# A change to a kernel

A Trainium2 kernel in Tile. Each change is traced through the code before it is run; then its result is given, and at the end why.

## The inputs

From the reference program:

~~~python
D_MODEL = 1024
BATCH = 1
SEQ = 2048
DEPTH = 1
DEC_BATCH = 8
DEC_SEQ = 4
PAST_LEN = 16384
PAGE_SIZE = 128
D_MIX = D_MODEL
GLA_HEADS = 4
GLA_DV = (D_MIX // 2) // GLA_HEADS
GLA_DK = GLA_DV // 2
GLA_KW = GLA_HEADS * GLA_DK
GLA_VW = GLA_HEADS * GLA_DV
GLA_GATE_RANK = 16
GLA_GATE_TAU = 16.0
SSD_INNER = D_MIX - GLA_VW
SSD_HEAD_DIM = 64
SSD_HEADS = SSD_INNER // SSD_HEAD_DIM
SSD_GROUPS = 2
SSD_STATE = 128
SSD_CONV = 4
SSD_CONV_CH = SSD_INNER + 2 * SSD_GROUPS * SSD_STATE
CHUNK = 64
MEM_LEN = 256
XA_HEADS = 4
XA_HEAD_DIM = D_MODEL // XA_HEADS
D_FF = -(-8 * D_MODEL // (3 * 256)) * 256
IN_SIZES = (GLA_KW, GLA_KW, GLA_VW, GLA_VW, GLA_GATE_RANK, SSD_INNER, SSD_CONV_CH, SSD_HEADS)
IN_COLS = sum(IN_SIZES)
EPS = 1e-6
kernel_name = 'hymba_gla_ssd_xmem_step'
~~~

The reference program's inputs, by name, type and shape:

~~~text
x_prompt: float32 [1, 2048, 1024]
x_sample: float32 [8, 4, 1024]
mem_prompt: float32 [1, 256, 1024]
state_gla: float32 [1, 8, 4, 64, 128]
state_ssm: float32 [1, 8, 8, 64, 128]
state_conv: float32 [1, 8, 3, 1024]
cache_mem_k: float32 [1, 8, 256, 4, 256]
cache_mem_v: float32 [1, 8, 256, 4, 256]
ln_mix_pre: float32 [1, 1024]
ln_mix_post: float32 [1, 1024]
w_in: float32 [1, 1024, 3096]
gla_gate_w2: float32 [1, 16, 256]
gla_gate_b: float32 [1, 256]
gla_norm_w: float32 [1, 128]
ssd_conv_w: float32 [1, 4, 1024]
ssd_conv_b: float32 [1, 1024]
ssd_dt_bias: float32 [1, 8]
ssd_A_log: float32 [1, 8]
ssd_D: float32 [1, 8]
ssd_norm_w: float32 [1, 512]
w_out: float32 [1, 1024, 1024]
ln_xa_pre: float32 [1, 1024]
ln_xa_post: float32 [1, 1024]
mem_norm_w: float32 [1, 1024]
w_xq: float32 [1, 1024, 1024]
w_xk: float32 [1, 1024, 1024]
w_xv: float32 [1, 1024, 1024]
w_xo: float32 [1, 1024, 1024]
ln_ffn_pre: float32 [1, 1024]
ln_ffn_post: float32 [1, 1024]
w_gate: float32 [1, 1024, 2816]
w_up: float32 [1, 1024, 2816]
w_down: float32 [1, 2816, 1024]
~~~

## The kernel

This version passes the check below. Parts that the changes do not touch are left out, as marked.

~~~python
from collections import deque
from contextlib import ExitStack
import numpy as np
import concourse.bass as bass
import concourse.tile as tile
from concourse import mybir
from concourse._compat import with_exitstack
from concourse.masks import make_identity
F32 = mybir.dt.float32
F32R = mybir.dt.float32r
I32 = mybir.dt.int32
# ... lines 12 to 17 stand in the diff
BT = 512
CH = 128
NS = 32
NR = 8
FF = 2816
FT = FF // P
EPS = 1e-6
MEM = 256
AHEAD = 40
COLS = dict(gmix=KT, gxa=KT, gff=KT, gmem=KT, gate_b=2, glaw=1, convw=32, convb=8, dtb=8, alog=8, Dh=8, D=4, ssd_w=4)
def f(ap):
    return ap.bitcast(F32)
@with_exitstack
def hymba_kernel(ctx: ExitStack, tc: tile.TileContext, a: dict, o: dict, dbg: dict | None = None):
# ... lines 32 to 36 left out
    const = ctx.enter_context(tc.tile_pool(name="const", bufs=1))
    sctx = ctx.enter_context(ExitStack())
    samp = sctx.enter_context(tc.tile_pool(name="samp", bufs=1, side="right"))
    small = ctx.enter_context(tc.tile_pool(name="small", bufs=4))
    wctx = ctx.enter_context(ExitStack())
    wp = wctx.enter_context(tc.tile_pool(name="wp", bufs=2))
# ... lines 43 to 45 left out
    def mxt():
        return mx.tile([P, 512], F32, name="mx")
    def acct():
        return acc.tile([P, 512], F32, name="acc")
    side, back = deque(), deque()
    def step(q):
        while q:
            try:
                next(q[0])
                return
            except StopIteration:
                q.popleft()
    def drain(q):
        while q:
            step(q)
    NJ = seq // 256
    mixT = tc.dram_tile([NJ, P, 2048], F32, name="mixT")
    def cload(name, shape, src, eng=None):
# ... lines 64 to 66 left out
    ident = const.tile([P, P], F32, name="ident")
# ... lines 68 to 81 left out
    gmix, gxa, gff, gmem, gate_b, glaw, convb, dtb, alog, Dh, Dw, ssdw = (
        cv[n] for n in ("gmix", "gxa", "gff", "gmem", "gate_b", "glaw", "convb", "dtb", "alog", "Dh", "D", "ssd_w"))
    convw = cv["convw"].rearrange("p (i j) -> p i j", j=4)
    last = [None]
    def wload(src, pieces=1, pool=None, raws=None):
        raw = (raws or wp).tile([P, 1024], F32, name="wraw", bufs=2)
        nc.sync.dma_start(out=raw, in_=src)
        hi, lo = ((pool or wp).tile([P, 1024], F32R, name=n, bufs=1 if pool else 3) for n in ("whi", "wlo"))
        w = 1024 // pieces
        with tc.high_priority(offset=AHEAD):
# ... lines 92 to 96 left out
    def three(ps, wh, wl, ah, al, start, stop, more=False):
        nc.tensor.matmul(ps, lhsT=wh, rhs=ah, start=start, stop=False, skip_group_check=more)
        nc.tensor.matmul(ps, lhsT=wh, rhs=al, start=False, stop=False, skip_group_check=more)
        nc.tensor.matmul(ps, lhsT=wl, rhs=ah, start=False, stop=stop, skip_group_check=more)
    def rstd_of(ss, n, width, rows=P, cols=1):
        ms = small.tile([P, 8], F32, name="ms")
        nc.vector.tensor_scalar(ms[:rows, :cols], ss, 1.0 / width, EPS, op0=ALU.mult, op1=ALU.add)
        rs = small.tile([P, 8], F32, name=n)
        nc.gpsimd.tensor_tensor(out=rs[:rows, :cols], in0=ms[:rows, :cols], in1=nhalf[:rows, :cols], op=ALU.pow)
        return rs
# ... lines 107 to 117 left out
        nc.scalar.activation(e, e, AF.Exp, scale=-1.0)
# ... lines 119 to 131 left out
        for j, ps in enumerate(pss):
            nc.scalar.activation(t[:, j], ps[:, 0:w], AF.Abs, bias=gate_b[:, j:j + 1])
            nc.vector.tensor_scalar(out[:, j], ps[:, 0:w], gate_b[:, j:j + 1], 0.0, op0=ALU.add, op1=ALU.min)
        nc.scalar.activation(t, t, AF.Exp, scale=-1.0)
        nc.scalar.activation(t, t, AF.Ln, bias=1.0)
# ... lines 137 to 145 left out
    pa1 = lctx.enter_context(tc.tile_pool(name="pa1", bufs=1, reuse_waits="tile"))
    actx = ExitStack()
    def right_pool(name):
        return actx.enter_context(tc.tile_pool(name=name, bufs=1, side="right", reuse_waits="tile"))
# ... lines 150 to 157 left out
    nxt = deque()
# ... lines 159 to 166 left out
            sss = small.tile([P, 8], F32, name="ss")
# ... lines 168 to 176 left out
        ss = small.tile([P, 8], F32, name="ss")
# ... lines 178 to 191 left out
        rs = rstd_of(ss[:, 0:4], "rs", D, cols=4)
        if has_s:
            nc.vector.tensor_copy(rcol[:, 0:4], rs[:, 0:4])
        ps = mxt()
# ... lines 196 to 211 left out
        sx = None
        if has_s:
            sx = pa1.tile([P, 8, NS], F32, name="sx")
# ... lines 215 to 223 left out
        for kt in range(KT):
# ... lines 225 to 244 left out
    for _ in tokens(0):
# ... lines 246 to 276 left out
    def memory():
      with ExitStack() as mctx:
        pm = mctx.enter_context(tc.tile_pool(name="pm", bufs=1, side="right"))
# ... lines 280 to 284 left out
        def load(q):
            r = mt_([P, 2, MEM], "memr", bufs=2)
            nc.scalar.dma_start(out=r, in_=a["memT"][q * 2 * P:(q + 1) * 2 * P].rearrange("(k p) m -> p k m", p=P))
            raws.append(r)
        def parts(q):
            r = raws[q]
            for k in range(2):
                kt = 2 * q + k
                nc.scalar.activation(mh[:, kt], r[:, k], AF.Copy, scale=gmem[:, kt:kt + 1])
                nc.vector.scalar_tensor_tensor(ml[:, kt], r[:, k], gmem[:, kt:kt + 1], f(mh)[:, kt], op0=ALU.mult, op1=ALU.subtract)
# ... lines 295 to 297 left out
        order = mctx.enter_context(ExitStack())
        order.enter_context(tc.issue_after(last[0].ins))
        ss = mt_([P, 2], "mss")
# ... lines 301 to 310 left out
        rs = rstd_of(ss[:, 0:2], "rs", D, cols=2)
        ps = mxt()
# ... lines 313 to 391 left out
    def block(b):
# ... lines 393 to 395 left out
        xh, xl, sx = xst.pop(b)
# ... lines 397 to 402 left out
        def pieces(pss):
            if has_s:
                return [(pss[0][:, 0:272], 0, 272, False), (pss[1][:, 0:240], 272, 512, False), (pss[1][:, 240:272], 0, 32, True)]
            return [(pss[0], 0, 512, False)]
# ... lines 407 to 454 left out
        for pp, lo, hi, of_s in fm_narrow(12):
# ... lines 456 to 462 left out
        drain(side)
# ... lines 464 to 499 left out
        bb = pa.tile([P, 4, BT], F32, name="bd")
# ... lines 501 to 561 left out
        drain(side)
# ... lines 563 to 565 left out
        if has_s:
            side.append(s_turn(s_z, psv, pa.tile([P, 512], F32, name="xdt")[:NS]))
            drain(back)
# ... lines 569 to 578 left out
        def turned(first, c, y):
            ps = mxt()
            for j in range(4):
                nc.tensor.transpose(ps[:, j * P:(j + 1) * P], y[:, j * P:(j + 1) * P], ident)
            if c % 2 == 0:
                mts[first] = pa2.tile([P, 2, 4, CH], F32, name="mt", bufs=2)
            m = mts[first][:, c % 2]
            if first:
                for j in range(4):
                    nc.scalar.activation(m[:, j], ps[:, j * P:(j + 1) * P], AF.Copy, scale=ssdw[:, j:j + 1])
            else:
                nc.scalar.activation(m, ps.rearrange("p (j t) -> p j t", t=CH), AF.Copy, scale=glaw)
            if c % 2 == 1:
                nc.scalar.dma_start(out=mixT[b * (NCH // 2) + c // 2].rearrange("p (h k t) -> p h k t", h=2, t=CH)[:, :, first:first + 4], in_=mts[first])
# ... lines 593 to 650 left out
            ss = small.tile([P, 8], F32, name="ss")
# ... lines 652 to 674 left out
        pg, psv = tm(1)
# ... lines 676 to 712 left out
        drain(side)
        if b + 1 < NB:
            drain(nxt)
# ... lines 716 to 755 left out
            ss = small.tile([P, 8], F32, name="ss")
# ... lines 757 to 770 left out
    drain(back)
# ... lines 772 to 781 left out
    hX = tc.dram_tile([seq, D], F32, name="hX")
    hXs = tc.dram_tile([NS, D], F32, name="hXs")
    sm2 = {}
    def sample_mixer():
      mixS, rsel, rmk = (sm2[n] for n in ("mixS", "rsel", "rmk"))
      with ExitStack() as mctx:
        pm = mctx.enter_context(tc.tile_pool(name="sm", bufs=1, side="right", reuse_waits="tile"))
# ... lines 789 to 1002 left out
            ss = small.tile([P, 8], F32, name="ss")
# ... lines 1004 to 1031 left out
    def residual(parts, ss, rows, xs, of=None):
        st = small.tile([P, 8], F32, name="st", bufs=2)
        nc.vector.tensor_tensor(st[:rows, 0:1], ss[:rows, 0:1], ss[:rows, 1:2], op=ALU.add)
        rs = rstd_of(st[:rows, 0:1], "rs", D, rows=rows)
        for m, x, s in zip(parts, xs, of or parts):
            nc.vector.scalar_tensor_tensor(m[:rows], s[:rows], rs[:rows, 0:1], x[:rows], op0=ALU.mult, op1=ALU.add)
# ... lines 1038 to 1041 left out
    half = lambda t: [t[:, 0:512], t[:, 512:1024]]
# ... lines 1043 to 1062 left out
        ps = mxt()
        for kt in range(KT):
# ... lines 1065 to 1073 left out
    def samples():
        nonlocal ps_
        yield from sample_mixer()
        with tc.tile_pool(name="ps", bufs=1, side="right", reuse_waits="tile") as ps_:
            for st in (s_mix, s_query, s_attend, s_out):
                yield from st()
    def s_mix():
        m = ps_.tile([NS, D], F32, name="s_h")
        ss = small.tile([P, 8], F32, name="s_sq", bufs=1)
# ... lines 1083 to 1087 left out
        ss = small.tile([P, 8], F32, name="ss")
        nc.scalar.activation(hn, m, AF.Square, accum_out=ss[:NS, 0:1])
        rs = rstd_of(ss[:NS, 0:1], "rs", D, rows=NS)
# ... lines 1091 to 1101 left out
    def s_attend():
        q = sv["qT"]
        psc = mxt()
        for r in range(NR):
            qm = ps_.tile([P, KT, NS], F32, name="sqm", bufs=1)
            nc.vector.tensor_tensor(qm, q, sm2["rmk"][:, r].rearrange("p s t -> p (s t)").unsqueeze(1).broadcast_to([P, KT, NS]), op=ALU.mult)
            for kt in range(KT):
                hd = kt // 2
# ... lines 1110 to 1116 left out
        nm = small.tile([P, 8], F32, name="nm")
        sm = small.tile([P, 8], F32, name="sm")
# ... lines 1119 to 1124 left out
        ps = mxt()
        for mt in range(2):
            nc.tensor.transpose(ps[:, mt * P:(mt + 1) * P], p[:, mt * P:(mt + 1) * P], ident)
        pT = ps_.tile([P, 8, NS], F32, name="spT", bufs=1)
# ... lines 1129 to 1144 left out
        ps = mxt()
# ... lines 1146 to 1153 left out
        ss = small.tile([P, 8], F32, name="s_sq", bufs=1)
# ... lines 1155 to 1162 left out
    accA = ctx.enter_context(tc.tile_pool(name="accA", bufs=2, space=PSUM))
    accB = ctx.enter_context(tc.tile_pool(name="accB", bufs=1, space=PSUM))
    accC = ctx.enter_context(tc.tile_pool(name="accC", bufs=1, space=PSUM))
    pf, praw, pst = (ctx.enter_context(tc.tile_pool(name=n, bufs=1, reuse_waits="tile")) for n in ("pf", "praw", "pst"))
    rctx, xctx = (ctx.enter_context(ExitStack()) for _ in range(2))
# ... lines 1168 to 1174 stand in the diff
        for g in list(posts):
            try:
                next(g)
            except StopIteration:
                posts.remove(g)
    NU = FT // 2
    xp = tc.dram_tile([7, NJ, P, 512], F32, name="xp")
    xps = tc.dram_tile([7, P, 2 * NS], F32, name="xps")
    xq = tc.dram_tile([NJ, P, 2048], F32, name="xq")
    pT = tc.dram_tile([NJ, P, 2048], F32, name="pT")
    aT = tc.dram_tile([NJ, P, NU, 512], F32, name="aT")
    wT = tc.dram_tile([4, P, NU, 512], F32, name="wT")
    yp = tc.dram_tile([NJ, P, 2048], F32, name="yp")
    BLOCKS = [list(range(j, min(j + 3, NJ))) for j in range(0, NJ, 3)]
    PARTS = [(0, 2), (2, 3), (5, 3), (8, 3)]
    AT = {"C11": 0, "C12": 1, "C21": 2, "C22": 3}
# ... lines 1191 to 1196 stand in the diff
        nc.vector.tensor_tensor(b(t, 1), b(b2, 1), b(t, 0), op=ALU.subtract)
        yield
        nc.vector.tensor_tensor(b(b2, 0), b(b2, 1), b(b2, 0), op=ALU.subtract)
        nc.vector.tensor_tensor(b(b1, 1), b(b1, 1), b(t, 1), op=ALU.subtract)
    def pieces(w, b1, b2, t, dst):
        def put(i, t, at):
            nc.gpsimd.dma_start(out=dst(i), in_=t[:, at * w:(at + 1) * w])
        put(0, b1, 0)
        put(1, b1, 1)
        put(5, b2, 1)
        for _ in sums(w, b1, b2, t):
            put(3, t, 0)
            put(2, t, 1)
            yield
        put(4, b2, 0)
        put(6, b1, 1)
    def sample_chunk():
# ... lines 1214 to 1232 stand in the diff
    def weight_sums(src, dst, u):
        b1, b2, t = (stage() for _ in range(3))
        for n, b in enumerate((b1, b2)):
            nc.sync.dma_start(out=b, in_=src(n))
        yield
        yield
        for _ in sums(512, b1, b2, t):
            nc.gpsimd.dma_start(out=dst[0][:, u], in_=t[:, 0:512])
            nc.gpsimd.dma_start(out=dst[1][:, u], in_=t[:, 512:1024])
            yield
# ... lines 1243 to 1329 stand in the diff
        srcs = [wd(0, 0), wd(0, 1), ts(1), ts(0), ts(2), wd(1, 1), ts(3)]
        def part(i, k0, k1):
# ... lines 1332 to 1341 stand in the diff
        ws = NS // 2 if blk == len(BLOCKS) - 1 else 0
        w = n * P + ws
        by = lambda r: r[:, 0:4 * w].rearrange("p (k w) -> p k w", w=w)
        def part(i, n0, n1):
# ... lines 1346 to 1412 stand in the diff
    def rows(j, m):
        return slice((2 * j + m) * P, (2 * j + m + 1) * P)
    def add_rows(t, src):
        nc.gpsimd.dma_start(out=t, in_=src, accum_op=ALU.add)
    def rstd_rows(ss):
        st = small.tile([P, 8], F32, name="sq3", bufs=4)
        nc.vector.tensor_tensor(st[:, 0:1], ss[:, 0:1], ss[:, 1:2], op=ALU.add)
        return rstd_of(st[:, 0:1], "rs", D)
    def scaled(y, rs, ga):
        nc.vector.scalar_tensor_tensor(y, y, rs[:, 0:1], ga, op0=ALU.mult, op1=ALU.mult)
    def pause(n):
# ... lines 1424 to 1434 stand in the diff
            if name in KEEP or name == "C21":
                nc.scalar.copy(t, ps)
            else:
                nc.vector.tensor_tensor(t, ps, t, op=ALU.add)
# ... lines 1439 to 1513 stand in the diff
            if i not in sg:
                sg[i] = pg.tile([P, 384], F32, name="sg", bufs=5)
            t = sg[i][:, 0:w]
            if name in KEEP:
                nc.scalar.copy(t, ps[:, 0:w])
            elif name == "C21":
# ... lines 1520 to 1526 stand in the diff
        js = BLOCKS[blk]
        n = len(js)
        og = pg.tile([P, 1536], F32, name="og")[:, 0:n * 512].rearrange("p (j q c) -> p j q c", q=4, c=P)
        by = lambda x: x[:, 0:n * P].rearrange("p (j c) -> p j c", c=P)
        def ev(name, ps):
            if name in KEEP:
                t = t3[KEEP[name]] = pg.tile([P, 384], F32, name="t", bufs=3)
                nc.scalar.copy(t[:, 0:w], ps[:, 0:w])
                return
            i = AT[name]
            s = sg[i]
            t = ps
            if name != "C21":
                t = t3[name]
                nc.vector.tensor_tensor(t[:, 0:w], ps[:, 0:w], t[:, 0:w], op=ALU.add)
            nc.vector.tensor_tensor(og[:, :, i], by(t), by(s), op=ALU.mult)
            if w > n * P:
                nc.vector.tensor_tensor(s_f[:, 2 * u + i // 2, i % 2], t[:, n * P:w], s[:, n * P:w], op=ALU.mult)
# ... lines 1545 to 1594 stand in the diff
        ss = small.tile([P, 8], F32, name="s_sq", bufs=1)
        ws = deque()
        def load(i):
            if i < 2 * FT:
                n, kt = divmod(i, FT)
                w = pd.tile([P, 512], F32, name="w", bufs=3)
                nc.sync.dma_start(out=w, in_=a["w_down"][n, kt // 2, :, (kt % 2) * 512:(kt % 2 + 1) * 512])
                ws.append(w)
# ... lines 1603 to 1605 left out
        for n in range(2):
            ps = mxt()
            for kt in range(FT):
                load(n * FT + kt + 2)
                g0 = (kt % 4) * 32
                nc.tensor.matmul(ps[g0:g0 + 32], lhsT=s_f[:, kt].rearrange("p h t -> p (h t)"), rhs=ws.popleft(),
                                 start=kt < 4, stop=kt >= FT - 4, tile_position=(0, g0))
# ... lines 1613 to 1632 stand in the diff
            return res_g(i)
# ... lines 1634 to 1647 stand in the diff
        rate[:] = RATES[kind]
        if kind == "o":
            gain_row(px, "ln_mix_post")
            for u in range(4):
                aux.append(weight_sums(lambda n, u=u: flat2(wqk)[n, u], wX[1], u))
        if kind == "s":
            for u in range(4):
                aux.append(weight_sums(lambda n, u=u: flat2(wvo)[n, u], wX[2], u))
        if kind == "v":
            gain_row(px, "ln_xa_post")
        if kind == "g":
            if i == 0:
                pg = fctx.enter_context(tc.tile_pool(name="pg", bufs=1, reuse_waits="tile"))
            for u in range(NU):
# ... lines 1662 to 1673 stand in the diff
        samp2 = ctx.enter_context(tc.tile_pool(name="samp2", bufs=1, side="right", reuse_waits="tile"))
        sm2["mixS"] = samp2.tile([P, 8, NS], F32, name="mixS")
        sm2["rsel"] = samp2.tile([NS, NR], F32, name="rsel")
        sm2["rmk"] = samp2.tile([P, NR, NR, 4], F32, name="rmk")
        s_f = samp2.tile([P, FT, 2, NS // 2], F32, name="s_f")
# ... lines 1679 to 1758 stand in the diff
def _tm(w):
    k, n = w.shape
    return np.ascontiguousarray(w.reshape(k // 256, 2, P, n // 512, 512).transpose(3, 0, 2, 1, 4)).reshape(n // 512, k // 256, P, 1024)
def _quads(w):
# ... lines 1763 to 1810 left out
def kernel(**inputs):
# ... lines 1812 to 1826 left out
    got = r.results[0]
    return tuple(np.ascontiguousarray(t) for t in unlay({n: got[f"out_{n}_dram"] for n in outs}, seq))
~~~

## The check

Each version is built for the chip and then run in the instruction-level simulator with its race detector on. The run must end, and the outputs must be finite and agree with the reference within bounds. A version can fail by a data race, a semaphore race, a deadlock, NaN or inf, wrong values, a read of memory that it has not written, or a refusal by the build. The simulator fills memory that was never written with NaN and refuses most reads of bytes that still belong to an earlier tile. Tile gives a tile its slot at its first write; tiles of one tag take their slots in the order in which the code first writes them, while other ready work may be reordered; a deadlock over slots is found when the kernel is built. The race detector takes semaphore waits and drains, with what follows from them, as order. Queue order serves between TensorE's matmuls and transposes, except in the row-tile case below; on another engine it does not order a compute instruction's write after an earlier compute instruction's read, whatever the distance. It also counts as data races, when nothing orders them, two engines on one PSUM bank and 32-partition quadrant, reads included; two matmuls from different row tiles of one tiling mode into one bank and quadrant; and two Pool instructions in which different Q7 cores both read or both write the same 16 partitions, the cores being counted from each operand's start partition. A wait on an engine's compute instruction covers its earlier compute instructions. Most reads of SBUF or PSUM bytes last written under another tensor's name are refused, padding included.

## Change 1, to the kernel above

~~~diff
--- before.py
+++ after.py
@@ -12,6 +12,7 @@
 AF = mybir.ActivationFunctionType
 ALU = mybir.AluOpType
 PSUM = bass.MemoryType.PSUM
+ENGINES = {getattr(mybir.EngineType, n) for n in ("PE", "DVE", "Activation", "Pool", "SP")}
 P = 128
 D = 1024
 KT = D // P
@@ -1168,7 +1169,6 @@
     rp = rctx.enter_context(tc.tile_pool(name="rx", bufs=1, reuse_waits="tile"))
     px = xctx.enter_context(tc.tile_pool(name="px", bufs=1, side="right", reuse_waits="tile"))
     RW = 2048
-    YB = 6
     pg = pd = samp2 = s_f = None
     posts = []
     def tick():
@@ -1191,6 +1191,21 @@
     KEEP = {"p0": "C11", "p2": "C12", "p3": "C22"}
     def stage():
         return pst.tile([P, 1024], F32, name="st", bufs=3)
+    chain, seen = {}, [None]
+    def pin(loose=False):
+        traced = nc.cur_bb.bb.instructions
+        k = len(traced)
+        new = []
+        while k and traced[k - 1] is not seen[0]:
+            k -= 1
+            new.append(traced[k])
+        for i in reversed(new):
+            if loose or i.engine not in ENGINES or not i.name.startswith("I-"):
+                continue
+            if i.engine in chain:
+                tc.add_manual_dep(i, chain[i.engine], mybir.DependencyInfo(mybir.DependencyClass.NoSync, mybir.DependencyReason.DATA), reason="order of issue")
+            chain[i.engine] = i.name
+        seen[0] = traced[len(traced) - 1]
     def sums(w, b1, b2, t):
         b = lambda t, i: t[:, i * w:(i + 1) * w]
         nc.vector.tensor_tensor(b(t, 0), b(b2, 0), b(b1, 0), op=ALU.subtract)
@@ -1214,19 +1229,25 @@
         cw = NS // 2
         w = 4 * cw
         t = [stage() for _ in range(3)]
+        hs = []
         for half in range(2):
-            h = pg.tile([P, D], F32, name="h")
+            h = pg.tile([P, D], F32, name="h", bufs=1)
             nc.sync.dma_start(out=h[:cw], in_=hXs[half * cw:(half + 1) * cw])
+            yield
+            yield
             ss = small.tile([P, 8], F32, name="ss")
             for n in range(2):
                 junk = mxt()
                 nc.scalar.activation(junk[:cw], h[:cw, n * 512:(n + 1) * 512], AF.Square, accum_out=ss[:cw, n:n + 1])
             nc.vector.tensor_tensor(ss[:cw, 2:3], ss[:cw, 0:1], ss[:cw, 1:2], op=ALU.add)
             rs = rstd_of(ss[:cw, 2:3], "rs", D, rows=cw)
+            yield
             nc.vector.tensor_scalar(h[:cw], h[:cw], rs[:cw, 0:1], None, op0=ALU.mult)
+            yield
             ps = mxt()
             for kt in range(KT):
                 nc.tensor.transpose(ps[:, kt * cw:(kt + 1) * cw], h[:cw, kt * P:(kt + 1) * P], ident[:cw, :cw])
+            yield
             nc.vector.tensor_tensor(t[half][:, 0:2 * w].rearrange("p (k t) -> p k t", t=cw), ps[:, 0:2 * w].rearrange("p (k t) -> p k t", t=cw),
                                     gff.unsqueeze(2).broadcast_to([P, KT, cw]), op=ALU.mult)
         yield from pieces(w, *t, lambda i: xps[i])
@@ -1243,87 +1264,91 @@
         nc.gpsimd.dma_start(out=dst[2][:, u], in_=b2[:, 0:512])
         nc.gpsimd.dma_start(out=dst[3][:, u], in_=b1[:, 512:1024])
         yield
-    def unit(got, src, n):
-        w = n * P
-        raw = praw.tile([P, 2048], F32, name="raw", bufs=2)
-        q = src(raw)
-        t = {}
-        def op(out, x, y, o):
-            t[out] = pf.tile([P, 512], F32, name="sum", bufs=2)[:, 0:w].rearrange("p (k c) -> p k c", c=P)
+    TURN = [0, 1, 3, 2, 5, 4, 6]
+    class Unit:
+        def __init__(self, src, n):
+            self.w = n * P
+            self.q = src(praw.tile([P, 2048], F32, name="raw", bufs=2))
+            self.t, self.got = {}, {}
+        def op(self, out, x, y, o):
+            t, q = self.t, self.q
+            t[out] = pf.tile([P, 512], F32, name="sum", bufs=2)[:, 0:self.w].rearrange("p (k c) -> p k c", c=P)
             x, y = (q[i] if isinstance(i, int) else t[i] for i in (x, y))
             nc.vector.tensor_tensor(t[out], x, y, op=o)
-        def parts(v):
+        def hi(self, i):
+            if i == 1:
+                self.op("S1", 2, 3, ALU.add)
+            if i == 3:
+                self.op("S2", "S1", 0, ALU.subtract)
+            if i == 2:
+                self.op("S4", 1, "S2", ALU.subtract)
+            if i == 5:
+                self.op("S3", 0, 2, ALU.subtract)
+            v = {0: self.q[0], 1: self.q[1], 6: self.q[3]}
+            v = v[i] if i in v else self.t[{3: "S1", 2: "S2", 5: "S4", 4: "S3"}[i]]
+            w = self.w
             s = pf.tile([P, 1024], F32R, name="s", bufs=4)
             hi, lo = s[:, 0:w], s[:, 512:512 + w]
             h3, l3 = (x.rearrange("p (k c) -> p k c", c=P) for x in (hi, lo))
             nc.scalar.activation(h3, v, AF.Copy)
-            nc.vector.tensor_tensor(l3, v, f(h3), op=ALU.subtract)
-            got.append((hi, lo))
-        yield
-        op("S1", 2, 3, ALU.add)
-        parts(q[0])
-        yield
-        op("S2", "S1", 0, ALU.subtract)
-        parts(q[1])
-        yield
-        parts(t["S2"])
-        yield
-        parts(t["S1"])
-        op("S4", 1, "S2", ALU.subtract)
-        yield
-        op("S3", 0, 2, ALU.subtract)
-        parts(t["S3"])
-        yield
-        parts(t["S4"])
-        yield
-        parts(q[3])
-        yield
-    def unit_x(got, src, j):
+            self.got[i] = hi, lo
+            return lambda: nc.vector.tensor_tensor(l3, v, f(h3), op=ALU.subtract)
+    def unit_x(src, j):
         def load(raw):
             nc.sync.dma_start(out=raw, in_=src[j])
             v = raw.rearrange("p (h u e t) -> p h u e t", h=2, e=2, t=P)
             return [v[:, i // 2, :, i % 2] for i in range(4)]
-        return unit(got, load, 4)
-    def unit_g(got, u, m):
+        return Unit(load, 4)
+    def unit_g(u, m):
         def load(raw):
             nc.sync.dma_start(out=raw, in_=a["w_gu"][m, u].rearrange("p q c -> p (q c)"))
             return [raw[:, i * 512:(i + 1) * 512].rearrange("p (k c) -> p k c", c=P) for i in range(4)]
-        return unit(got, load, 4)
-    def unit_d(got, p, j):
+        return Unit(load, 4)
+    def unit_d(p, j):
         u0, n = PARTS[p]
         def load(raw):
             r = raw[:, 0:n * 512]
             nc.sync.dma_start(out=r, in_=aT[j][:, u0:u0 + n].rearrange("p u c -> p (u c)"))
             v = r.rearrange("p (u e h t) -> p u e h t", e=2, h=2, t=P)
             return [v[:, :, i % 2, i // 2] for i in range(4)]
-        return unit(got, load, n)
-    res = [None] * 7
-    made = [0]
-    ring = [7, None]
-    def room():
-        k = made[0] % ring[0]
-        made[0] += 1
-        return (ring[1] if k == 7 else rp).tile([P, 2 * RW], F32R, name=f"r{k}")
-    def residents(loads):
-        flat = [(i, ld) for i in range(7) for ld in loads[i]]
-        q = deque()
-        def ld(k):
-            if k < len(flat):
-                q.append(flat[k][1](stage()))
-        for k in range(3):
-            ld(k)
-        yield
-        for k, (i, _) in enumerate(flat):
-            if k == 0 or flat[k - 1][0] != i:
-                r = room()
-                hi, lo = r[:, 0:RW], r[:, RW:2 * RW]
-            for v, at in q.popleft():
-                nc.scalar.activation(at(hi), v, AF.Copy)
-                nc.vector.tensor_tensor(at(lo), v, f(at(hi)), op=ALU.subtract)
-            ld(k + 3)
-            if k + 1 == len(flat) or flat[k + 1][0] != i:
-                res[i] = hi, lo
-                yield
+        return Unit(load, n)
+    made, ring = [0], [7, None]
+    inside, spent = {}, set()
+    class Pieces:
+        def __init__(self, k, loads):
+            self.k, self.at, self.full = k, {}, set()
+            self.flat = [(i, n + 1 == len(loads[i]), ld) for i in TURN for n, ld in enumerate(loads[i])]
+            self.n, self.lo, self.q = 0, None, deque()
+        def load(self):
+            n = self.n + len(self.q)
+            if n < len(self.flat):
+                self.q.append(self.flat[n][2](stage()))
+        def smaller(self):
+            if self.lo:
+                self.lo()
+                self.lo = None
+                i, end, _ = self.flat[self.n - 1]
+                if end:
+                    self.full.add(i)
+        def step(self):
+            self.smaller()
+            if self.n == len(self.flat):
+                return
+            i, _, _ = self.flat[self.n]
+            if i not in self.at:
+                k = made[0] % ring[0]
+                if k in inside and inside[k] not in spent:
+                    return
+                made[0] += 1
+                inside[k] = self.k, i
+                r = (ring[1] if k == 7 else rp).tile([P, 2 * RW], F32R, name=f"r{k}")
+                self.at[i] = r[:, 0:RW], r[:, RW:2 * RW]
+            v, at = self.q.popleft()
+            hi, l = (at(r) for r in self.at[i])
+            nc.scalar.activation(hi, v, AF.Copy)
+            self.lo = lambda: nc.vector.tensor_tensor(l, v, f(hi), op=ALU.subtract)
+            self.n += 1
+            self.load()
     def res_w(w, t, u0, n):
         wd = lambda h, e: w[h, u0:u0 + n, :, e * 512:(e + 1) * 512].rearrange("u p c -> p u c")
         ts = lambda i: t[i][:, u0:u0 + n]
@@ -1332,10 +1357,10 @@
             def load(t):
                 v = t[:, 0:(k1 - k0) * 512]
                 nc.sync.dma_start(out=v.rearrange("p (k c) -> p k c", c=512), in_=srcs[i][:, k0:k1])
-                return [(v, lambda r: r[:, k0 * 512:k1 * 512])]
+                return v, lambda r: r[:, k0 * 512:k1 * 512]
             return load
         cuts = [(0, 2), (2, n)] if n > 2 else [(0, n)]
-        return residents([[part(i, *c) for c in cuts] for i in range(7)]), 512
+        return [[part(i, *c) for c in cuts] for i in range(7)], 512
     def res_g(blk):
         js = BLOCKS[blk]
         n = len(js)
@@ -1346,67 +1371,18 @@
             def load(t):
                 v = t[:, 0:(n1 - n0) * 512]
                 nc.sync.dma_start(out=v.rearrange("p (j c) -> p j c", c=512), in_=xp[i, js[n0]:js[n0] + n1 - n0].rearrange("j p c -> p j c"))
-                return [(v.rearrange("p (j k c) -> p k j c", k=4, c=P), lambda r: by(r)[:, :, n0 * P:n1 * P].rearrange("p k (j c) -> p k j c", c=P))]
+                return v.rearrange("p (j k c) -> p k j c", k=4, c=P), lambda r: by(r)[:, :, n0 * P:n1 * P].rearrange("p k (j c) -> p k j c", c=P)
             return load
         def sample_part(i):
             def load(t):
                 v = t[:, 0:4 * ws]
                 nc.sync.dma_start(out=v, in_=xps[i])
-                return [(v.rearrange("p (k c) -> p k c", c=ws), lambda r: by(r)[:, :, n * P:w])]
+                return v.rearrange("p (k c) -> p k c", c=ws), lambda r: by(r)[:, :, n * P:w]
             return load
         cuts = [(0, 2), (2, n)] if n > 2 else [(0, n)]
-        return residents([[part(i, *c) for c in cuts] + ([sample_part(i)] if ws else []) for i in range(7)]), w
-    tail = [None]
-    rate, due = [0, 0], [0, 0]
-    aux = deque()
-    def group(got, n, w, ev, nxt_):
-        def product(ps, i, start, rs):
-            (sh, sl), (rh, rl) = got[i], rs[i]
-            for k in range(n):
-                ks, c = slice(k * P, (k + 1) * P), slice(k * w, (k + 1) * w)
-                three(ps[:, 0:w], sh[:, ks], sl[:, ks], rh[:, c], rl[:, c], start and k == 0, k == n - 1, not start)
-        def after():
-            for q in nxt_:
-                step(q)
-            tick()
-            for i, q in enumerate((back, aux)):
-                due[i] += rate[i]
-                while due[i] >= 10:
-                    due[i] -= 10
-                    step(q)
-        A = accA.tile([P, 512], F32, name="accA")
-        product(A, 0, True, res)
-        ev("p0", A)
-        after()
-        if tail[0]:
-            tail[0]()
-        B = accB.tile([P, 512], F32, name="accB")
-        product(B, 1, True, res)
-        ev("C11", B)
-        after()
-        product(A, 2, False, res)
-        ev("p2", A)
-        after()
-        C = accC.tile([P, 512], F32, name="accC")
-        product(C, 3, True, res)
-        ev("p3", C)
-        after()
-        product(A, 4, False, res)
-        ev("C22", A)
-        after()
-        product(C, 5, False, res)
-        ev("C12", C)
-        after()
-        mine = list(res)
-        def last(between=None):
-            product(A, 6, False, mine)
-            if between:
-                between()
-            ev("C21", A)
-            after()
-            tail[0] = None
-        tail[0] = last
+        return [[part(i, *c) for c in cuts] + ([sample_part(i)] if ws else []) for i in range(7)], w
     gain = {}
+    later = []
     def gain_row(pool, src):
         gain[src] = pool.tile([P, D], F32, name="ga")
         nc.sync.dma_start(out=gain[src], in_=a[src].broadcast_to([P, D]))
@@ -1424,11 +1400,11 @@
         for _ in range(n):
             yield
     def quads(j, post, squares):
-        y, ss = {}, {}
+        y, ss, both = {}, {}, {}
         def ev(name, ps):
             m, n = divmod(AT[KEEP.get(name, name)], 2)
             if m not in y:
-                y[m] = px.tile([P, D], F32, name="y", bufs=YB)
+                y[m] = px.tile([P, D], F32, name="y", bufs=4)
                 if squares:
                     ss[m] = small.tile([P, 8], F32, name="sq2", bufs=8)
             t = half(y[m])[n]
@@ -1439,75 +1415,78 @@
             if name in KEEP:
                 return
             if squares:
-                nc.scalar.activation(mxt() if name == "C22" else ps, t, AF.Square, accum_out=ss[m][:, n:n + 1])
+                later.append(lambda: nc.scalar.activation(mxt(), t, AF.Square, accum_out=ss[m][:, n:n + 1]))
             if name in ("C12", "C21"):
-                posts.append(post(j, m, y, ss))
+                posts.append(post(j, m, y[m], ss.get(m), both))
         return ev
-    def turned_to(src, dst, by=None):
+    def turned(u, by=None):
+        ps = [mxt(), mxt()]
+        for kt in range(KT):
+            nc.tensor.transpose(ps[kt // 4][:, kt % 4 * P:(kt % 4 + 1) * P], u[:, kt * P:(kt + 1) * P], ident)
         for n in range(2):
-            ps = mxt()
-            for kk in range(4):
-                kt = 4 * n + kk
-                nc.tensor.transpose(ps[:, kk * P:(kk + 1) * P], src[:, kt * P:(kt + 1) * P], ident)
-            d = half(dst)[n]
+            d = half(u)[n]
             if by is None:
-                nc.scalar.copy(d, ps)
+                nc.scalar.copy(d, ps[n])
             elif n == 0:
                 for kk in range(4):
-                    nc.scalar.activation(d[:, kk * P:(kk + 1) * P], ps[:, kk * P:(kk + 1) * P], AF.Copy, scale=by[:, kk:kk + 1])
+                    nc.scalar.activation(d[:, kk * P:(kk + 1) * P], ps[n][:, kk * P:(kk + 1) * P], AF.Copy, scale=by[:, kk:kk + 1])
             else:
-                nc.vector.tensor_tensor(d.rearrange("p (k t) -> p k t", t=P), ps.rearrange("p (k t) -> p k t", t=P),
+                nc.vector.tensor_tensor(d.rearrange("p (k t) -> p k t", t=P), ps[n].rearrange("p (k t) -> p k t", t=P),
                                         by[:, 4:8].unsqueeze(2).broadcast_to([P, 4, P]), op=ALU.mult)
     def after_rows(j, m, y, ss, ga, x):
+        yield
+        yield
         rs = rstd_rows(ss)
         yield
         scaled(y, rs, gain[ga])
         add_rows(y, x[rows(j, m)])
         yield from pause(4)
         nc.gpsimd.dma_start(out=hX[rows(j, m)], in_=y)
-        u = px.tile([P, D], F32, name="u", bufs=2)
+        u = px.tile([P, D], F32, name="u", bufs=4)
         s2 = small.tile([P, 8], F32, name="ss")
         nc.scalar.activation(u, y, AF.Square, accum_out=s2[:, 0:1])
+        yield
         rs = rstd_of(s2[:, 0:1], "rs", D)
         yield
         nc.scalar.activation(u, y, AF.Copy, scale=rs[:, 0:1])
         yield
-        yield
         return u
-    def after_mix(j, m, y, ss):
-        u = yield from after_rows(j, m, y[m], ss[m], "ln_mix_post", a["x"])
-        turned_to(u, y[m])
-        yield
-        nc.gpsimd.dma_start(out=xq[j][:, m * D:(m + 1) * D], in_=y[m])
-    def after_scores(j, m, y, _):
-        y = y[m]
+    def after_mix(j, m, y, ss, _):
+        u = yield from after_rows(j, m, y, ss, "ln_mix_post", a["x"])
+        turned(u)
+        yield
+        nc.gpsimd.dma_start(out=xq[j][:, m * D:(m + 1) * D], in_=u)
+    def after_scores(j, m, y, *_):
         yv = y.rearrange("p (h m) -> p h m", m=MEM)
         sm = small.tile([P, 8], F32, name="sm")
         nm = small.tile([P, 8], F32, name="nm")
+        yield
         nc.vector.tensor_reduce(nm[:, 0:4], yv, axis=mybir.AxisListType.X, op=ALU.max, negate=True)
-        yield
-        for hd in range(4):
-            nc.scalar.activation(yv[:, hd], yv[:, hd], AF.Exp, bias=nm[:, hd:hd + 1], accum_out=sm[:, hd:hd + 1])
+        for h0 in (0, 2):
+            yield
+            for hd in (h0, h0 + 1):
+                nc.scalar.activation(yv[:, hd], yv[:, hd], AF.Exp, bias=nm[:, hd:hd + 1], accum_out=sm[:, hd:hd + 1])
         yield
         nc.vector.reciprocal(sm[:, 0:4], sm[:, 0:4])
-        u = px.tile([P, D], F32, name="u", bufs=2)
-        for hd in range(4):
+        u = px.tile([P, D], F32, name="u", bufs=4)
+        for hd in (1, 3, 0, 2):
             t = u[:, hd * MEM:(hd + 1) * MEM]
             if hd % 2:
+                nc.vector.tensor_scalar(t, yv[:, hd], sm[:, hd:hd + 1], None, op0=ALU.mult)
+            else:
                 nc.scalar.activation(t, yv[:, hd], AF.Copy, scale=sm[:, hd:hd + 1])
-            else:
-                nc.vector.tensor_scalar(t, yv[:, hd], sm[:, hd:hd + 1], None, op0=ALU.mult)
-        yield
-        yield
-        turned_to(u, y)
-        yield
-        nc.gpsimd.dma_start(out=pT[j][:, m * D:(m + 1) * D], in_=y)
-    def after_values(j, m, y, ss):
-        u = yield from after_rows(j, m, y[m], ss[m], "ln_xa_post", hX)
-        turned_to(u, y[m], gff)
+        yield
+        yield
+        turned(u)
+        yield
+        nc.gpsimd.dma_start(out=pT[j][:, m * D:(m + 1) * D], in_=u)
+    def after_values(j, m, y, ss, both):
+        u = yield from after_rows(j, m, y, ss, "ln_xa_post", hX)
+        turned(u, gff)
+        both[m] = u
         if m:
             yield
-            yield from pieces(512, y[0], y[1], px.tile([P, D], F32, name="u", bufs=2), lambda i: xp[i, j])
+            yield from pieces(512, both[0], u, stage(), lambda i: xp[i, j])
     def evac_gate(sg, w):
         def ev(name, ps):
             i = AT[KEEP.get(name, name)]
@@ -1520,7 +1499,7 @@
                 nc.scalar.activation(t, ps[:, 0:w], AF.Silu)
             else:
                 nc.vector.tensor_tensor(t, ps[:, 0:w], t, op=ALU.add)
-                nc.scalar.activation(t, t, AF.Silu)
+                later.append(lambda: nc.scalar.activation(t, t, AF.Silu))
         return ev
     def evac_up(sg, w, blk, u):
         t3 = {}
@@ -1545,50 +1524,48 @@
             if name == "C21":
                 nc.gpsimd.dma_start(out=aT[js[0]:js[0] + n, :, u].rearrange("j p c -> p j c"), in_=og.rearrange("p j q c -> p j (q c)"))
         return ev
-    def after_last(j, m, y):
+    def after_down(j, m, y):
         add_rows(y, yp[j][:, m * D:(m + 1) * D])
-        yield from pause(5)
+        yield from pause(6)
         ss = small.tile([P, 8], F32, name="sq2", bufs=8)
         for n in range(2):
             nc.scalar.activation(mxt(), half(y)[n], AF.Square, accum_out=ss[:, n:n + 1])
+        yield
         rs = rstd_rows(ss)
         yield
         scaled(y, rs, gain["ln_ffn_post"])
         add_rows(y, hX[rows(j, m)])
         yield from pause(5)
         nc.gpsimd.dma_start(out=o["y"][rows(j, m)], in_=y)
-    def evac_d(p, j):
-        y = pd.tile([P, 2048], F32, name="y", bufs=4)
+    def evac_d(p, j, z, h):
+        y = {}
         final = p == len(PARTS) - 1
-        last = final and j == NJ - 1
-        if last:
-            ss = [small.tile([P, 8], F32, name="sq2", bufs=8) for _ in range(2)]
-            hs = pd.tile([P, 2048], F32, name="y", bufs=4)
-            nc.sync.dma_start(out=y, in_=yp[j])
-            nc.sync.dma_start(out=hs.rearrange("p (m c) -> p m c", m=2), in_=hX[2 * j * P:(2 * j + 2) * P].rearrange("(m p) c -> p m c", p=P))
+        ss = [small.tile([P, 8], F32, name="sq2", bufs=8) for _ in range(2)] if z else None
         def ev(name, ps):
-            i = AT[KEEP.get(name, name)]
-            t = y[:, i * 512:(i + 1) * 512]
-            if not last and (name in KEEP or name == "C21"):
-                nc.scalar.copy(t, ps)
+            m, n = divmod(AT[KEEP.get(name, name)], 2)
+            if m not in y:
+                y[m] = pd.tile([P, D], F32, name="y", bufs=7)
+            t = half(y[m])[n]
+            if name in KEEP or name == "C21":
+                if z:
+                    nc.vector.tensor_tensor(t, ps, half(z[m])[n], op=ALU.add)
+                else:
+                    nc.scalar.copy(t, ps)
             else:
                 nc.vector.tensor_tensor(t, ps, t, op=ALU.add)
             if name in KEEP:
                 return
-            if last:
-                m, n = divmod(i, 2)
+            if z:
                 nc.scalar.activation(mxt() if name == "C22" else ps, t, AF.Square, accum_out=ss[m][:, n:n + 1])
                 nc.vector.tensor_tensor(t, t, half(gain["ln_ffn_post"])[n], op=ALU.mult)
-                if name in ("C12", "C21"):
-                    r = y[:, m * D:(m + 1) * D]
-                    residual([r], ss[m], P, [hs[:, m * D:(m + 1) * D]])
-                    nc.sync.dma_start(out=o["y"][rows(j, m)], in_=r)
-            elif final:
-                if name in ("C12", "C21"):
-                    m = i // 2
-                    posts.append(after_last(j, m, y[:, m * D:(m + 1) * D]))
-            elif name == "C21":
-                nc.gpsimd.dma_start(out=yp[j], in_=y, **(dict(accum_op=ALU.add) if p else {}))
+            if name in ("C12", "C21"):
+                if z:
+                    residual([y[m]], ss[m], P, [h[m]])
+                    nc.sync.dma_start(out=o["y"][rows(j, m)], in_=y[m])
+                elif final:
+                    posts.append(after_down(j, m, y[m]))
+                else:
+                    nc.gpsimd.dma_start(out=yp[j][:, m * D:(m + 1) * D], in_=y[m], **(dict(accum_op=ALU.add) if p else {}))
         return ev
     def samples_down():
         m = pd.tile([P, D], F32, name="m")[:NS]
@@ -1613,20 +1590,29 @@
                 yield
             t = m[:, n * 512:(n + 1) * 512]
             fold(t, ps)
+            yield
             nc.scalar.activation(ps[:NS], t, AF.Square, accum_out=ss[:NS, n:n + 1])
+            yield
             nc.vector.tensor_tensor(t, t, half(gain["ln_ffn_post"])[n][:NS], op=ALU.mult)
             yield
-        h = pd.tile([P, 2048], F32, name="y", bufs=4)[:NS, 0:D]
+        h = pd.tile([P, D], F32, name="y", bufs=7)[:NS]
         nc.sync.dma_start(out=h, in_=hXs)
         yield
+        yield
         residual([m], ss, NS, [h])
+        yield
         nc.sync.dma_start(out=o["ys"], in_=m[:NS])
         yield
     passes = [(kind, 0, list(range(NJ))) for kind in "osv"]
     passes += [("g", b, [(u, m) for u in range(NU) for m in range(2)]) for b in range(len(BLOCKS))]
     passes += [("d", p, list(range(NJ))) for p in range(len(PARTS))]
-    RATES = {"o": (0, 4), "s": (0, 4), "v": (0, 0), "g": (4, 4), "d": (0, 2)}
+    RATES = {"o": (0, 4), "s": (0, 4), "v": (0, 0), "g": (4, 4), "d": (0, 4)}
+    rate, due = [0, 0], [0, 0]
+    aux = deque()
     flat2 = lambda w: w.rearrange("n u p k c -> n u p (k c)")
+    work = [(k, g, len(gs) - n) for k, (_, _, gs) in enumerate(passes) for n, g in enumerate(gs)]
+    begins = [n == 0 or work[n - 1][0] != k for n, (k, _, _) in enumerate(work)]
+    XG, GD = 3, 3 + len(BLOCKS)
     def stays(k):
         kind, i, _ = passes[k]
         if kind == "g":
@@ -1634,14 +1620,12 @@
         if kind == "d":
             return res_w(a["w_down"], wT, *PARTS[i])
         return res_w(*{"o": (a["w_out"], wX[0]), "s": (flat2(wqk), wX[1]), "v": (flat2(wvo), wX[2])}[kind], 0, 4)
-    def unit_of(k, g):
-        got = []
-        kind, i, _ = passes[k]
-        if kind == "g":
-            return got, deque([unit_g(got, *g)])
-        if kind == "d":
-            return got, deque([unit_d(got, i, g)])
-        return got, deque([unit_x(got, {"o": mixT, "s": xq, "v": pT}[kind], g)])
+    units = {}
+    def load_unit(n):
+        if n < len(work):
+            k, g, _ = work[n]
+            kind, i, _ = passes[k]
+            units[n] = unit_g(*g) if kind == "g" else unit_d(i, g) if kind == "d" else unit_x({"o": mixT, "s": xq, "v": pT}[kind], g)
     def enter(k):
         nonlocal pg, pd
         kind, i, _ = passes[k]
@@ -1662,12 +1646,12 @@
                 if u % (len(BLOCKS) - 1) == i:
                     aux.append(weight_sums(lambda n, u=u: a["w_down"][n, u], wT, u))
         if kind == "d" and i == 0:
-            tail[0]()
             fctx.close()
             pd = ctx.enter_context(tc.tile_pool(name="pd", bufs=1, reuse_waits="tile"))
             gain_row(pd, "ln_ffn_post")
             aux.append(samples_down())
             ring[:] = 8, pd
+            made[0] = 7
     def leave_attention():
         nonlocal samp2, s_f
         xctx.close()
@@ -1679,80 +1663,133 @@
         back.append(samples())
     def before_loads(k):
         kind, i, _ = passes[k]
-        drain(aux)
+        if kind != "d":
+            drain(aux)
         if kind == "g" and i + 2 == len(BLOCKS):
+            pin()
             drain(back)
+            pin(True)
             drain(deque([sample_chunk()]))
-    fctx = ctx.enter_context(ExitStack())
-    work = [(k, g, len(gs) - n) for k, (_, _, gs) in enumerate(passes) for n, g in enumerate(gs)]
-    XG = 3
-    loads, width = stays(0)
-    ready = deque([loads])
-    got, first = unit_of(*work[0][:2])
-    while first or ready:
-        step(ready)
-        step(first)
-    nxt = unit_of(*work[1][:2])
-    step(nxt[1])
     def change_rooms():
         nonlocal rp, RW
         rctx.close()
         RW = 1536
         made[0] = 0
+        inside.clear()
         rp = ctx.enter_context(tc.tile_pool(name="rf", bufs=1, reuse_waits="tile"))
+    order = []
+    for n, (k, _, _) in enumerate(work):
+        first = [(n, 0)]
+        if n:
+            first.insert(0 if begins[n] and k in (XG, GD) else 1, (n - 1, 6))
+        order += first + [(n, i) for i in TURN[1:6]]
+    order.append((len(work) - 1, 6))
+    NAMES = {0: "p0", 1: "C11", 2: "p2", 3: "p3", 4: "C22", 5: "C12", 6: "C21"}
+    fctx = ctx.enter_context(ExitStack())
+    seen[0] = nc.cur_bb.bb.instructions[len(nc.cur_bb.bb.instructions) - 1]
+    ahead_ = 4
+    lo = [None]
+    def part(e):
+        if lo[0]:
+            lo[0]()
+            lo[0] = None
+        if e < len(order):
+            n, i = order[e]
+            lo[0] = units[n].hi(i)
+            if i == 6:
+                load_unit(n + 2)
+    def pieces_of(k):
+        loads, width[k] = stays(k)
+        p = Pieces(k, loads)
         for _ in range(3):
-            step(ready)
-    evs = {}
-    for n, (k, g, left) in enumerate(work):
-        kind, i, gs = passes[k]
-        if k == XG and left == len(gs):
-            tail[0](change_rooms)
-            while ready:
-                step(ready)
-        if left == len(gs):
-            enter(k)
-        w = width
-        after_ = unit_of(*work[n + 2][:2]) if n + 2 < len(work) else None
-        todo = [nxt[1]] if nxt else []
-        if left == 2 and kind != "d":
-            before_loads(k)
-        if k + 1 < len(passes):
-            if left == 2:
-                loads, width_ = stays(k + 1)
-                ready = deque([loads])
-                step(ready)
-            if left == 1:
-                width = width_
-                if k + 1 != XG:
-                    todo.append(ready)
-        if kind == "g":
-            u, m = g
-            if m == 0:
-                sg = {}
-                ev = evac_gate(sg, w)
+            p.load()
+        return p
+    width = {}
+    now, coming = pieces_of(0), None
+    load_unit(0)
+    load_unit(1)
+    for e in range(ahead_):
+        now.step()
+        now.step()
+        part(e)
+    evs, banks, held = {}, {}, {}
+    z = h = None
+    for e, (n, i) in enumerate(order):
+        k, g, left = work[n]
+        kind, b, gs = passes[k]
+        if i == 0:
+            cur = n
+            if begins[n]:
+                if coming:
+                    now, coming = coming, None
+                enter(k)
+            held[n] = now
+            w = width[k]
+            if kind == "g":
+                if g[1] == 0:
+                    sg = {}
+                evs[n] = evac_gate(sg, w) if g[1] == 0 else evac_up(sg, w, b, g[0])
+            elif kind == "d":
+                if n + 1 == len(work):
+                    z, h = [stage(), stage()], [stage(), pd.tile([P, D], F32, name="m")]
+                    for m in range(2):
+                        nc.sync.dma_start(out=z[m], in_=yp[g][:, m * D:(m + 1) * D])
+                        nc.sync.dma_start(out=h[m], in_=hX[rows(g, m)])
+                evs[n] = evac_d(b, g, z, h)
             else:
-                ev = evac_up(sg, w, i, u)
-            group(got, 4, w, ev, todo)
-        elif kind == "d":
-            ev = evs.pop(n) if n in evs else evac_d(i, g)
-            if n + 1 < len(work):
-                evs[n + 1] = evac_d(passes[work[n + 1][0]][1], work[n + 1][1])
-            group(got, PARTS[i][1], 512, ev, todo)
-        else:
-            ev = quads(g, *{"o": (after_mix, "ln_mix_post"), "s": (after_scores, None), "v": (after_values, "ln_xa_post")}[kind])
-            group(got, 4, 512, ev, todo)
+                evs[n] = quads(g, *{"o": (after_mix, True), "s": (after_scores, False), "v": (after_values, True)}[kind])
+            if left == 2 and k + 1 < len(passes):
+                before_loads(k)
+                coming = pieces_of(k + 1)
+        nt = PARTS[b][1] if kind == "d" else 4
+        w = width[k]
+        if i == 0:
+            banks[n, "A"] = accA.tile([P, 512], F32, name="accA")
+        if i == 1:
+            banks[n, "B"] = accB.tile([P, 512], F32, name="accB")
+        if i == 3:
+            banks[n, "C"] = accC.tile([P, 512], F32, name="accC")
+        ps = banks[n, {1: "B", 3: "C", 5: "C"}.get(i, "A")]
+        while i not in held[n].full:
+            held[n].step()
+        (sh, sl), (rh, rl) = units[n].got[i], held[n].at[i]
+        start = i in (0, 1, 3)
+        for kt in range(nt):
+            ks, c = slice(kt * P, (kt + 1) * P), slice(kt * w, (kt + 1) * w)
+            three(ps[:, 0:w], sh[:, ks], sl[:, ks], rh[:, c], rl[:, c], start and kt == 0, kt == nt - 1, not start)
+        if i == 6 and n + 1 < len(work) and begins[n + 1] and k + 1 == XG:
+            change_rooms()
+            for _ in range(4):
+                coming.step()
+        if left == 1:
+            spent.add((k, i))
+        evs[n](NAMES[i], ps)
+        todo, later[:] = list(later), []
+        for fn in todo:
+            fn()
+        part(e + ahead_)
+        p = coming if work[cur][2] == 1 and work[cur][0] + 1 != XG else now if begins[cur] else None
+        if p:
+            p.step()
+            if k == XG and begins[cur]:
+                p.step()
+        tick()
+        due[1] += rate[1]
+        while due[1] >= 10:
+            due[1] -= 10
+            step(aux)
+        pin()
+        due[0] += rate[0]
+        while due[0] >= 10:
+            due[0] -= 10
+            step(back)
+        pin(True)
         if samp2 is None and k == XG and not posts:
             leave_attention()
-        if nxt:
-            drain(nxt[1])
-            got = nxt[0]
-        if after_:
-            step(after_[1])
-        nxt = after_
-    tail[0]()
     while posts:
         tick()
     drain(aux)
+    pin()
 def _fm(w):
     k, n = w.shape
     return np.ascontiguousarray(w.reshape(k // P, P, n // P, P).transpose(2, 1, 0, 3)).reshape(n // P, P, k)
~~~

### Trace

1. Hunks in order.
- Constants: adds `ENGINES`. `YB` goes.
- `pin`: chains traced instructions per engine with NoSync edges; `chain`, `seen`.
- `sample_chunk`: more yields, `h` with `bufs=1`, unused `hs`.
- `Unit` replaces `unit`: order `TURN`, tags "raw" (2), "sum" (2), "s" (4); the low part becomes a deferred closure.
- `Pieces` replaces `residents`: tag "st" (3), rooms `r{k}` guarded by `inside`/`spent`.
- `res_w`/`res_g`: return load lists.
- `group` and `tail` go; `later` added.
- `quads`, `turned`, `after_*`: "y" 4, "u" 4; the transposed result goes back into `u`; `after_values` takes `stage()` for its `t`.
- `evac_gate`: Silu deferred. `evac_d`: "y" is [P, 1024] × 7; the last unit uses `z`, `h` from `stage()` and "m".
- `samples_down`: yields. `RATES["d"]` is (0, 4).
- `enter`, `before_loads`, `change_rooms`, and a new main loop over `order` with `ahead_ = 4`.

2. Product order. `TURN` is 0, 1, 3, 2, 5, 4, 6. Bank A receives 0, 2, 4, 6, bank C receives 3, 5, B receives 1, as in the removed `group`. p0 and p2 are copied out of A before products 2 and 4 add to it; p3 leaves C before 5. C12 and C22 swap, and their kept parts (p2, p3) exist by then. The sums are unchanged.

3. `Unit.hi` values: 3 uses S1, 2 uses S2, 5 uses S4, 4 uses S3, equal to the old `got` list. Does S4 reuse the slot of S1 before S1's deferred subtract? `part` begins with `lo[0]()`, so the subtract of piece 3 is traced before `hi(2)` writes S4. Likewise S3 over S2. Closed by that line.

4. "s" has 4 slots and `part(e + ahead_)` is traced after product e, so the slot of piece e is refilled after its matmuls. The low part of piece e+4 is traced in iteration e+1, well before product e+4. No gap there.

5. "raw": `load_unit(n + 2)` is traced inside the part for (n, 6), before the deferred subtract that reads `q[3]` of unit n. Its DMA on SP must wait for a DVE instruction of the next iteration. For an ordinary unit that iteration is (n,5), where no DVE work needs an SP load traced after this one: aux steps at most once per iteration and `weight_sums` has two yields between its loads and its subtraction. No cycle.

6. "st" in pass 0. There are 14 pieces; 8 are consumed before the loop, 11 loaded. Iterations e=0, 1, 2 load pieces 11, 12, 13. Aux accumulates 4 per iteration, so the first `weight_sums` step falls at e=2, after piece 13's load. Its third step, which writes `t`, falls at e=7. Pieces 11 to 13 are consumed at e=3 to 5, and the last subtract is forced at e=7 by `while i not in held[n].full` before product (0, 6), ahead of aux. Three slots suffice; DVE order holds.

7. Rooms. Passing from pass 0 to 1, room 0 holds (0, 0), spent at (7,0); pieces follow `TURN`, so each room is spent before the forced `while` needs it. For "d", pass GD fills rooms 0–6 during the last gate unit, then `made[0] = 7` with ring 8 gives room 7 to the next pass's first piece. The `while` ends in each.

8. "st" at the change from "v" (k=2) to the gate pass (k=3=XG). NJ = 2048/256 = 8, so "v" is n=16..23. Question: who holds the three slots while `after_values` asks for `stage()`?
 - At (22, 0), `left == 2`: `coming = pieces_of(k + 1)` calls `p.load()` three times, each a `stage()` written by an SP DMA. Call them P0, P1, P2. All three slots are theirs.
 - Stepping: `p = coming if work[cur][2] == 1 and work[cur][0] + 1 != XG else ...` excludes this pass. The first `coming.step()` is at (23, 6), after `change_rooms()`. Only there do ACT and DVE read P0.

9. Iterations from (22,0): 0 (22,0); 1 (21,6); 2 (22,1); 3 (22,3); 4 (22,2); 5 (22,5); 6 (22,4); 7 (23,0); 8 (22,6); 9 (23,1); 10 (23,3); 11 (23,2); 12 (23,5); 13 (23,4); 14 (23,6).
 The post for j=5, m=1 is appended at iteration 1 and ticked at once. Ticks: 1, 2 bare yields; 3 `rstd_rows`; 4–7 `scaled`, `add_rows`, `pause(4)`; 8 square; 9 `rstd_of`; 10 copy; 11 `turned`, then `yield` under `if m`; 12 `pieces(512, both[0], u, stage(), ...)`.
 Tick 12 is iteration 12. For j=4 it is iteration 5. Both fall after P0–P2's loads and before iteration 14.

10. What does tick 12 write first? `sums` begins with `nc.vector.tensor_tensor(b(t, 0), b(b2, 0), b(b1, 0), ...)`, a DVE write into the new "st" tile, so it needs a slot. P0–P2 are first written earlier in the code, so by the tag's order they have the slots. A slot returns only after P0's last reader, `self.lo`, a DVE subtract traced at iteration 14.

11. Could the scheduler move that subtract ahead? `tick()` runs before `pin()`, not the loose form, so the write of `t` joins the DVE chain; the iteration 14 subtract joins later, and `add_manual_dep(i, chain[i.engine], ...)` puts it behind. Thus `t` waits for P0's release, the release waits for the subtract, and the subtract must issue after `t`. The cycle is closed. The old code took this `t` from `px` tag "u", and it had no chain, so it met neither half.

12. Could earlier use have left a spare slot? The tag has `bufs=3` and three loads precede; none is read before iteration 14. Nothing conditional on data can avoid it. Passes 0 to 1 and 1 to 2 escape because their posts do not call `stage()`.

13. Remaining places, briefly. The `px` bytes stay 8 × 4 KiB for "y" plus "u"; `pd` "y" falls from 32 to 28 KiB. The `later` closures bind per-call `t`, `m`, `n` and run before `tick`, so statistics precede the posts' `rstd_rows`. No refusal for space or operands appears in the printed lines.

14. Weighing. The certain fault is the slot cycle on "st" between `after_values` (j=4 first) and the gate pass's preloaded pieces. It lies in the schedule itself, so the build should report it before any simulated value exists. Forecast: a deadlock over slots.

Verdict before the run: it deadlocks (chance of passing: 4 in 100).

### Result

The version deadlocked.

~~~text
DeadlockException: Deadlock detected!
Tile y_8664 (needed by I-8666, InstTensorCopy from kernel.py::1412) is waiting for a slot of tag 'y' (without tag= or offset=, a tile's tag is its name) of pool 'px' (bufs=4); all of that tag's slots are held by y_8346, y_8395, y_8489, y_8562.
Tile raw_8783 (needed by I-8784, InstDMACopy from kernel.py::1298) is waiting for a slot of tag 'raw' (without tag= or offset=, a tile's tag is its name) of pool 'praw' (bufs=2); all of that tag's slots are held by raw_8427, raw_8594.
If the tiles on a line above must be live at the same time, raise bufs= for their tag or give some of them another tag.
  line 1861, in kernel: with tile.TileContext(nc) as tc:
~~~

## Trying a fix

The first line of the message concerns px tag "y", not "st". In pass "o", `y` tiles are first written at iterations 0, 2, 6, 9 and 13. The first tile's post starts at 4, and its last read, the copy into `u`, comes at tick 10, iteration 13, after the fifth tile's `nc.scalar.copy`. Both are ACT instructions, so `pin` keeps that order and four slots close a cycle; the second line's `raw` waits downstream. The yields that the change added to `after_rows` set this off with `bufs=4`. One fewer costs no bytes. Steps 8, 10 and 11 name a later cycle on "st": `t` belongs in the four "u" slots. The same slip recurs when `weight_sums` writes `t` before the incoming pass's last subtract, in pass "s" and gate block 1: there `aux` must wait.

~~~diff
--- before.py
+++ after.py
@@ -1436,5 +1436,4 @@
     def after_rows(j, m, y, ss, ga, x):
         yield
-        yield
         rs = rstd_rows(ss)
         yield
@@ -1487,5 +1486,5 @@
         if m:
             yield
-            yield from pieces(512, both[0], u, stage(), lambda i: xp[i, j])
+            yield from pieces(512, both[0], u, px.tile([P, D], F32, name="u", bufs=4), lambda i: xp[i, j])
     def evac_gate(sg, w):
         def ev(name, ps):
@@ -1778,5 +1777,6 @@
         while due[1] >= 10:
             due[1] -= 10
-            step(aux)
+            if kind == "d" or not (now.lo or now.q):
+                step(aux)
         pin()
         due[0] += rate[0]
~~~

The last read of `y` moves to tick 9, one iteration before the fifth tile. In "v" the live "u" tiles are two of one unit, its `t` and the next unit's first: four, with releases traced before the fifth. With `aux` held until the incoming pieces are lowered, `b1`, `b2` and `t` have all three "st" slots. No pool grows. The remaining risk is a later fault behind this early one, in left-out lines, PSUM tags or the "d" passes. Chance of passing: 62 in 100.

The patched version passed the check.

The run confirms that the patch as a whole clears the reported `y` cycle for the check; no chip run was made. It cures that fault and keeps `bufs=4`, giving up one `yield` of slack after the post is appended. No run tested the "u" hunk or the `aux` hunk alone, so neither the "st" cycles nor their cures are proven. `bufs=5` on `y` is another place to mend, if 4 KiB is free.

## Why change 1 failed

A tile beyond the last slot cannot be written until the last use of some tile that holds a slot has finished, so edges that put the last use of every such tile behind the write close a cycle. The rule follows from `pin`, `bufs=4` and the stated slot rule. Before the change, `YB = 6` left a slot free at this point, and no edge fixed the order on ACT.

On a chip. The build stops while the instructions are being ordered, so no program exists and nothing reaches a chip.

The trace in hindsight. The forecast named the right kind of failure by another cause: the trace blamed `st` in the "v" pass, while the schedule stops at unit 2 of the first pass.

Step 14 is false in "the build should report" the `st` cycle: the report concerns `y`. Step 13 summed "8 × 4 KiB" correctly but never tested four `y` slots against the post's length, although step 9 had listed the ticks of the same `after_rows`, with the copy at the tenth. Step 12 is false in "Passes 0 to 1 and 1 to 2 escape": from pass 0 to 1, by the code, the third step of `weight_sums` writes `t` at (9,0), while `b1`, `b2` and the incoming pass's last piece hold the three `st` slots. That piece's last subtract is traced only at (8,6), the next trip, so `pin` puts it behind `t`. No run showed this cycle either.

The `st` cycle of steps 8 to 12 recounts correctly from the code (trips 5, 12 and 14 after (22,0)), but no run showed it. The patched version takes that tile from "u" instead, so its pass leaves open whether the cycle would have been reported.

To carry over. When a change pins each engine to trace order and cuts a tag's `bufs`, compare the trip that first writes the tile beyond the last slot with the trips that trace the last use of each tile that holds a slot. If the first of those falls in the same trip, check which is traced first. The build deadlocks when the last use of every tile that holds a slot is ordered behind that write, by the chain when both run on one engine, or by edges across engines.
